# A change to a kernel

A Trainium2 kernel in Tile for eight cores. Each change is traced through the code before it is run; then its result is given, and at the end why.

## The inputs

From the reference program:

~~~python
D_MODEL = 2048
BATCH = 1
SEQ = 256
DEPTH = 1
SSD_HEADS = 32
SSD_HEAD_DIM = 64
SSD_WIDTH = SSD_HEADS * SSD_HEAD_DIM
SSD_GROUPS = 8
SSD_STATE = 128
SSD_CONV = 4
SSD_CHUNK = 128
SSD_XBC = SSD_WIDTH + 2 * SSD_GROUPS * SSD_STATE
SSD_NORM_EPS = 1e-5
S5_GROUP_CH = 16
S5_GROUPS = 64
S5_WIDTH = S5_GROUPS * S5_GROUP_CH
S5_STATE = 64
RWKV_HEADS = 16
RWKV_HEAD_DIM = 64
RWKV_WIDTH = RWKV_HEADS * RWKV_HEAD_DIM
RWKV_LORA = 64
RWKV_LNX_EPS = 64e-5
N_BRANCHES = 3
COL_SIZES = (SSD_WIDTH, SSD_XBC, SSD_HEADS, S5_WIDTH, S5_WIDTH, 4 * RWKV_WIDTH, RWKV_LORA, RWKV_LORA, N_BRANCHES * D_MODEL)
IN_COLS = sum(COL_SIZES)
DEEPNORM_ALPHA = (2 * DEPTH) ** 0.25
DEEPNORM_BETA = (8 * DEPTH) ** -0.25
LN_EPS = 1e-5
kernel_name = 'hybrid_ssd_s5_rwkv7_gated_deepnorm'
~~~

The reference program's inputs, by name, type and shape, before any split over the cores:

~~~text
x: bfloat16 [1, 256, 2048]
w_in: bfloat16 [1, 2048, 18592]
ssd_conv_w: bfloat16 [1, 4, 4096]
ssd_conv_b: bfloat16 [1, 4096]
ssd_dt_bias: bfloat16 [1, 32]
ssd_a_log: bfloat16 [1, 32]
ssd_d: bfloat16 [1, 32]
ssd_norm_w: bfloat16 [1, 2048]
s5_lambda_re: bfloat16 [1, 64, 64]
s5_lambda_im: bfloat16 [1, 64, 64]
s5_log_dt: bfloat16 [1, 64]
s5_b_re: bfloat16 [1, 64, 64, 16]
s5_b_im: bfloat16 [1, 64, 64, 16]
s5_c_re: bfloat16 [1, 64, 16, 64]
s5_c_im: bfloat16 [1, 64, 16, 64]
s5_d: bfloat16 [1, 1024]
s5_w_glu: bfloat16 [1, 1024, 1024]
s5_b_glu: bfloat16 [1, 1024]
rwkv_mu: bfloat16 [1, 4, 1024]
rwkv_mu_lora: bfloat16 [1, 2, 64]
rwkv_w0: bfloat16 [1, 1024]
rwkv_w2: bfloat16 [1, 64, 1024]
rwkv_a0: bfloat16 [1, 1024]
rwkv_a2: bfloat16 [1, 64, 1024]
rwkv_k_k: bfloat16 [1, 1024]
rwkv_k_a: bfloat16 [1, 1024]
rwkv_r_k: bfloat16 [1, 16, 64]
rwkv_lnx_w: bfloat16 [1, 1024]
rwkv_lnx_b: bfloat16 [1, 1024]
gate_b: bfloat16 [1, 3, 2048]
w_branch_a: bfloat16 [1, 2048, 2048]
w_branch_b: bfloat16 [1, 1024, 2048]
w_branch_c: bfloat16 [1, 1024, 2048]
w_out: bfloat16 [1, 2048, 2048]
ln_g: bfloat16 [1, 2048]
ln_b: bfloat16 [1, 2048]
~~~

## The kernel

This version passes the check below. Parts that the changes do not touch are left out, as marked.

~~~python
import numpy as np
import ml_dtypes
from concourse import mybir
import concourse.bass as bass
BF = mybir.dt.bfloat16
F32 = mybir.dt.float32
ACT = mybir.ActivationFunctionType
ALU = mybir.AluOpType
ADD, MUL, SUB, MAX, MIN, POW = ALU.add, ALU.mult, ALU.subtract, ALU.max, ALU.min, ALU.pow
OFF_Z, OFF_X, OFF_B, OFF_C, OFF_DT = 0, 2048, 4096, 5120, 6144
OFF_U, OFF_ZB, OFF_R, OFF_LORA, OFF_G = 6176, 7200, 8224, 12320, 12448
ALPHA = 2.0 ** 0.25
NW4 = 14
ALL = ("core_a", "core_b", "hbm")
def input_shard_spec():
    return {
        "ssd_dt_bias": (None, ALL), "ssd_a_log": (None, ALL), "ssd_d": (None, ALL),
        "ssd_norm_w": (None, ALL),
        "s5_lambda_re": (None, ALL, None), "s5_lambda_im": (None, ALL, None), "s5_log_dt": (None, ALL),
        "s5_b_re": (None, ALL, None, None), "s5_b_im": (None, ALL, None, None),
        "s5_c_re": (None, ALL, None, None), "s5_c_im": (None, ALL, None, None),
        "s5_d": (None, ALL), "s5_w_glu": (None, None, ALL), "s5_b_glu": (None, ALL),
        "rwkv_mu": (None, None, ALL), "rwkv_w0": (None, ALL), "rwkv_w2": (None, None, ALL),
        "rwkv_a0": (None, ALL), "rwkv_a2": (None, None, ALL), "rwkv_k_k": (None, ALL),
        "rwkv_k_a": (None, ALL), "rwkv_r_k": (None, ALL, None),
        "rwkv_lnx_w": (None, ALL), "rwkv_lnx_b": (None, ALL),
        "gate_b": (None, None, ALL),
        "w_branch_a": (None, None, ALL), "w_branch_b": (None, None, ALL), "w_branch_c": (None, None, ALL),
        "w_out": (None, None, ALL), "ln_g": (None, ALL), "ln_b": (None, ALL),
    }
def _masks():
    i = np.arange(128)[:, None]
    j = np.arange(128)[None, :]
    b64 = (i // 64) == (j // 64)
    b8 = (i // 8) == (j // 8)
    m = {}
    m["ident"] = i == j
    m["m8T"] = b8 & (i < j)
    m["m8"] = b8 & (j < i)
    m["mpp"] = b64 & ~b8 & (j < i)
    m["sT"] = b64 & (i < j)
    m["iT"] = b64 & (i <= j)
    m["tri"] = i <= j
    m["ones"] = np.ones((128, 128))
    m["strict"] = i > j
    m["b64"] = b64
    m["iota"] = np.broadcast_to(np.arange(256), (128, 256))
    g8 = np.arange(8)[None, None, :]
    m["bsel"] = (g8 == 2 * np.arange(4)[None, :, None] + (np.arange(128) // 64)[:, None, None]).reshape(128, 32)
    m["hsel"] = np.stack([np.arange(128) < 64, np.arange(128) >= 64], axis=1)
    names = list(m)
    at = dict(zip(names, np.cumsum([0] + [m[n].shape[1] for n in names])))
    at["end"] = sum(m[n].shape[1] for n in names)
    return at, {n: m[n].shape[1] for n in names}, np.concatenate([m[n].astype(np.float32) for n in names], axis=1).astype(ml_dtypes.bfloat16)
def kernel(tc, ins, outs):
    nc = tc.nc
    V, S, G, T, SP = nc.vector, nc.scalar, nc.gpsimd, nc.tensor, nc.sync
    pid = nc.sync.partition_id()
    pid_a = nc.gpsimd.partition_id()
    m_at, m_w, mk = _masks()
    masks_d = nc.inline_tensor(mk, name="mask_table")
    import contextlib
    with contextlib.ExitStack() as es:
        P1 = es.enter_context(tc.tile_pool(name="p1", bufs=1))
        WP = es.enter_context(tc.tile_pool(name="wp", bufs=1))
        PS = es.enter_context(tc.psum_pool(name="ps", bufs=1))
        TAGS = {}
        for tag, bufs, nms in (
                ("f1", 12, "kinv_y kinv_n yrs_y yrs_n grs_y grs_n x2_0_a x2_1_a B2_a C2_a e_n e_ex kkn kp bv du ys zc xm_f kx_f rx_f vx_f zc_f zbs_th zs2_0_th zs2_1_th x2_0_t x2_1_t B2_t C2_t tw lw cx kf kk0 kinv b2 y2 yrs yn tg grs yf yc0 zct"),
                ("hop", 20, "N8 N8T F FT Q0 S2 S2T Gm GT S4T T8T E ET Qa E2 E2T Qb E4T Qc"),
                ("t2", 7, "dar ysd vr vi ra ra2 sr si mf mf2 hf xal cbk bbk"),
                ("irb", 2, "ir0b ir1b ir2b"),
                ("t4", 2, "rt_a rt_k bu DA")):
            for n in nms.split():
                TAGS[n] = (tag, bufs)
                if tag == "hop":
                    TAGS[n + "_0"] = TAGS[n + "_1"] = (tag, bufs)
        def tl(shape, dt=BF, name="t"):
            if name in TAGS:
                tag, bufs = TAGS[name]
                return P1.tile(shape, dt, name=name, tag=tag, bufs=bufs)
            return P1.tile(shape, dt, name=name)
        def w4(shape, name):
            return WP.tile(shape, BF, name=name, tag="w4", bufs=NW4)
        PSB = {"ms": 2, "pj": 3, "rw": 3}
        def psum(kind, shape, dt=F32, bufs=None):
            kind = {"big": "ms", "rh": "rw"}.get(kind, kind)
            return PS.tile(shape, dt, name=kind, tag=kind, bufs=PSB[kind])
        big = []
        def load(out, in_, window=3):
            ins_ = SP.dma_start(out=out, in_=in_)
            if len(big) >= window:
                tc.add_manual_dep(ins_.ins, big[-window].ins.name,
                                  mybir.DependencyInfo(mybir.DependencyClass.Sync, mybir.DependencyReason.DATA),
                                  reason="load window")
            big.append(ins_)
            return ins_
        rst = tl([128, 256], F32, name="rst")
        G.memset(rst[:], 1.0)
        for c in range(4):
            G.memset(rst[:, 64 * c:64 * c + 1], 0.0)
        mt = tl([128, m_at["end"]], name="masks")
        S.dma_start(out=mt[:], in_=masks_d[:, :])
        M = {n: mt[:, m_at[n]:m_at[n] + m_w[n]] for n in m_w}
        ident = M["ident"]
        xs_ = []
        for a in range(2):
            t = w4([128, 2048], "x_sb%d" % a)
            load(out=t[:], in_=ins["x"][0][a * 128:(a + 1) * 128, :])
            xs_.append(t)
        st = tl([64, 128], name="stage")
        V.memset(st[:], 0.0)
        cw, cb_ = ins["ssd_conv_w"][0], ins["ssd_conv_b"]
        def row(eng, r0, n, src):
            eng.dma_start(out=st[r0:r0 + n, :], in_=src)
        row(S, 28, 1, ins["rwkv_mu_lora"][0].rearrange("a b -> (a b)").unsqueeze(0))
        row(S, 24, 4, ins["rwkv_mu"][0])
        for r, nme in ((29, "rwkv_w0"), (30, "rwkv_a0"), (31, "rwkv_k_k")):
            row(S, r, 1, ins[nme][:, :])
        st5 = tl([16, 128], name="stage_s5")
        V.memset(st5[:], 0.0)
        ldt2 = tl([4, 2], name="ldt2")
        dd2 = tl([2, 2], name="dd2")
        bre = tl([128, 4, 16], name="bre")
        bim = tl([128, 4, 16], name="bim")
        cre = tl([128, 64], name="cre")
        cim = tl([128, 64], name="cim")
        dtba = tl([128, 2, 4], name="dtba")
        stl = tl([64, 128], name="stage_late")
        V.memset(stl[:], 0.0)
        wl2 = tl([128, 128], name="wl2")
        def rowl(r0, n, src):
            G.dma_start(out=stl[r0:r0 + n, :], in_=src)
        G.dma_start(out=ldt2[:], in_=ins["s5_log_dt"][0].rearrange("(i g) -> i g", g=2))
        G.dma_start(out=dtba[:, 0, :], in_=ins["ssd_dt_bias"][0].partition_broadcast(128))
        G.dma_start(out=dtba[:, 1, :], in_=ins["ssd_a_log"][0].partition_broadcast(128))
        G.dma_start(out=st5[0:4, :], in_=ins["s5_lambda_re"][0].rearrange("(i g) p -> i (g p)", g=2))
        G.dma_start(out=st5[4:8, :], in_=ins["s5_lambda_im"][0].rearrange("(i g) p -> i (g p)", g=2))
        G.dma_start(out=st5[8:9, :], in_=ins["s5_d"][:, :])
        G.dma_start(out=bre[:], in_=ins["s5_b_re"][0].rearrange("(i g) p h -> (g p) i h", g=2))
        G.dma_start(out=bim[:], in_=ins["s5_b_im"][0].rearrange("(i g) p h -> (g p) i h", g=2))
        G.dma_start(out=cre[:], in_=ins["s5_c_re"][0].rearrange("g h p -> (g h) p"))
        G.dma_start(out=cim[:], in_=ins["s5_c_im"][0].rearrange("g h p -> (g h) p"))
        row(G, 32, 1, ins["rwkv_k_a"][:, :])
        row(G, 33, 1, ins["rwkv_r_k"][0].rearrange("a b -> (a b)").unsqueeze(0))
        G.dma_start(out=wl2[0:64, :], in_=ins["rwkv_w2"][0])
        G.dma_start(out=wl2[64:128, :], in_=ins["rwkv_a2"][0])
        for t in range(2):
            rowl(4 * t, 4, cw[:, bass.ds(pid_a * 256 + t * 128, 128)])
        rowl(8, 4, cw[:, bass.ds(pid_a * 128 + 2048, 128)])
        rowl(12, 4, cw[:, bass.ds(pid_a * 128 + 3072, 128)])
        rowl(16, 2, cb_[0][bass.ds(pid_a * 256, 256)].rearrange("(t c) -> t c", c=128))
        rowl(18, 1, cb_[:, bass.ds(pid_a * 128 + 2048, 128)])
        rowl(19, 1, cb_[:, bass.ds(pid_a * 128 + 3072, 128)])
        G.dma_start(out=dd2[:], in_=ins["ssd_d"][0].rearrange("(i g) -> i g", g=2))
        rowl(20, 2, ins["ssd_norm_w"][0].rearrange("(t c) -> t c", c=128))
        rowl(36, 6, ins["gate_b"][0].rearrange("b (t c) -> (b t) c", c=128))
        for r, nme in ((23, "s5_b_glu"), (34, "rwkv_lnx_w"), (35, "rwkv_lnx_b")):
            rowl(r, 1, ins[nme][:, :])
        lngb = tl([128, 2, 256], name="lngb")
        G.dma_start(out=lngb[:, 0, :], in_=ins["ln_g"][0].partition_broadcast(128))
        G.dma_start(out=lngb[:, 1, :], in_=ins["ln_b"][0].partition_broadcast(128))
        w = ins["w_in"][0]
        def wload(name, off, cols, mult, dyn=True):
            o = pid * mult + off if dyn else off
            n = 2048 // cols if cols >= 128 else 16
            ts = []
            for s in range(16 // min(n, 16)):
                t = w4([128, n, cols], name + str(s)) if cols >= 128 else tl([128, n, cols], name=name)
                load(out=t[:],
                             in_=w[s * n * 128:(s + 1) * n * 128, bass.ds(o, cols)].rearrange("(j p) c -> p j c", p=128))
                ts.append(t)
            return lambda j, c0=0, c1=cols: ts[j // n][:, j % n, c0:c1]
        w_dt = wload("w_dt", OFF_DT, 4, 4)
        w_lora = wload("w_lora", OFF_LORA, 128, 0, dyn=False)
        w_k = wload("w_k", OFF_R + 1024, 128, 128)
        w_v = wload("w_v", OFF_R + 2048, 128, 128)
# ... lines 178 to 187 left out
        w_g = [wload("w_g%d" % b, OFF_G + b * 2048, 256, 256) for b in range(3)]
        def wrows(src, nj, name):
            src = src.rearrange("(j p) c -> p j c", p=128)
            ts = []
            for s in range(nj // 8):
                t = w4([128, 8, 256], name + str(s))
                load(out=t[:], in_=src[:, s * 8:(s + 1) * 8, :])
                ts.append(t)
            return lambda j, c0=0, c1=256: ts[j // 8][:, j % 8, c0:c1]
        wbr = {nme: wrows(ins["w_branch_" + nme][0], nj, "wb" + nme) for nme, nj in (("a", 16), ("b", 8), ("c", 8))}
        wo = wrows(ins["w_out"][0], 16, "wo")
# ... lines 199 to 203 left out
        yc_all = tl([128, 8, 256], name="yc_all")
        mg_all = tl([128, 8, 512], name="mg_all")
        st_all = tl([128, 8, 8], name="st_all")
        o_all = tl([128, 8, 512], name="o_all")
        shared = [yg_all, ya_all, yb_all, yc_all, mg_all, st_all, o_all]
        cc = es.enter_context(tc.collective(replica_groups=[list(range(8))],
                                            shared_outs=[t[:] for t in shared], sems=7))
        sems = list(cc.sems)
        def bcast(k, mine):
            inc = cc.remote_dma_broadcast_einops(shared[k][:], mine, remote_sem=sems[k], repeat="R p f -> S p R f")
            cc.wait_inc(sems[k], inc, acquire=[shared[k][:]])
        LATE = (set(range(24)) - {22}) | {34, 35} | set(range(36, 42))
        prm = tl([128, 64], F32, name="prm")
        prml = tl([128, 64], F32, name="prml")
        der = tl([128, 32], F32, name="der")
        derl = tl([128, 32], F32, name="derl")
        prm5 = tl([128, 16], F32, name="prm5")
        pldt = tl([128, 4], F32, name="pldt")
        S5R = {22: 8, 42: 0, 46: 4}
        def col(r, n=1):
            if r in S5R:
                return prm5[:, S5R[r]:S5R[r] + n]
            return (prml if r in LATE else prm)[:, r:r + n]
        dcol = lambda r, n=1: (derl if r >= 9 else der)[:, r:r + n]
        def early_params():
            pst = psum("rw", [128, 64], BF)
            T.transpose(pst[:], st[:], ident[0:64, 0:64])
            V.tensor_copy(prm[:], pst[:])
            V.tensor_scalar(dcol(0, 5), col(24, 5), -1.0, 1.0, MUL, ADD)
            V.tensor_scalar(dcol(5, 2), col(29, 2), 0.5, None, MUL)
            V.tensor_scalar(dcol(7), col(32), 0.5, None, MUL)
            V.tensor_scalar(dcol(8), col(32), -0.5, 1.0, MUL, ADD)
        def late_params():
            ps_ = psum("ms", [128, 64], BF, bufs=2)
            T.transpose(ps_[:], stl[:], ident[0:64, 0:64])
            V.tensor_copy(prml[:], ps_[:])
            V.tensor_scalar(dcol(9), col(23), 0.5, None, MUL)
            V.tensor_scalar(dcol(10, 6), col(36, 6), 0.5, None, MUL)
            V.tensor_scalar(dcol(18, 2), col(20, 2), 0.5, None, MUL)
            d2b = tl([2, 2, 64], name="d2b")
            V.tensor_copy(d2b[:], dd2[:].unsqueeze(2).to_broadcast([2, 2, 64]))
            pst2 = psum("big", [128, 2], BF)
            T.transpose(pst2[:], d2b[:].rearrange("p a b -> p (a b)"), ident[0:2, 0:2])
            V.tensor_scalar(derl[:, 16:18], pst2[:], 0.5, None, MUL)
        def s5_params():
            ps_ = psum("big", [128, 16], BF)
            T.transpose(ps_[:], st5[:], ident[0:16, 0:16])
            V.tensor_copy(prm5[:], ps_[:])
            l2b = tl([4, 2, 64], name="l2b")
            V.tensor_copy(l2b[:], ldt2[:].unsqueeze(2).to_broadcast([4, 2, 64]))
            ps2 = psum("big", [128, 4], BF)
            T.transpose(ps2[:], l2b[:].rearrange("p a b -> p (a b)"), ident[0:4, 0:4])
            V.tensor_copy(pldt[:], ps2[:])
        es.enter_context(tc.manual_schedule(engines={mybir.EngineType.PE}))
        xT = tl([128, 16, 256], name="xT")
        for g4 in range(4):
            px = psum("big", [128, 4, 256], BF)
            for j in range(4):
                for a in range(2):
                    T.transpose(px[:, j, a * 128:(a + 1) * 128],
                                xs_[a][:, (g4 * 4 + j) * 128:(g4 * 4 + j + 1) * 128], ident)
            if g4 % 2:
                S.copy(xT[:, g4 * 4:g4 * 4 + 4, :], px[:])
            else:
                V.tensor_copy(xT[:, g4 * 4:g4 * 4 + 4, :], px[:])
        early_params()
        def proj(wt, ct=0):
            p = psum("pj", [128, 256])
            for j in range(16):
                T.matmul(p[:], wt(j, ct * 128, ct * 128 + 128), xT[:, j, :], start=(j == 0), stop=(j == 15))
            return p
        def act(out, in_, f=ACT.Identity, **kw):
            return S.activation(out, in_, f, **kw)
        I32 = mybir.dt.int32
        def rsqrt(x, name):
            y = tl(list(x.shape), F32, name=name + "_y")
            t = tl(list(x.shape), F32, name=name + "_n")
            V.tensor_scalar(y[:].bitcast(I32), x.bitcast(I32), 1, None, ALU.logical_shift_right)
            V.tensor_scalar(y[:].bitcast(I32), y[:].bitcast(I32), -1, 0x5f3759df, MUL, ADD)
            for k in range(2):
                V.tensor_tensor(t[:], y[:], y[:], MUL)
                V.scalar_tensor_tensor(t[:], t[:], -0.5, x, MUL, MUL)
                V.scalar_tensor_tensor(x if k else y[:], t[:], 1.5, y[:], ADD, MUL)
        def inv_root(sqs, sel, mul, add, out_kind, lo=None):
            n = sel.shape[-1]
            ps_ = psum(out_kind, [128, 2, n])
            for a in range(2):
                for k, sq in enumerate(sqs):
                    T.matmul(ps_[:, a, :], sq[:, a * 128:(a + 1) * 128], sel, start=(k == 0), stop=(k == len(sqs) - 1))
            rnm = "ir%d" % len(inv_names)
            inv_names.append(rnm)
            x = tl([128, 2, n], F32, name=rnm)
            if lo:
                V.tensor_scalar(x[:], ps_[:], mul, None, MAX)
            else:
                V.tensor_scalar(x[:], ps_[:], mul, add, MUL, ADD)
            rsqrt(x[:], rnm)
            xb = tl([128, 2, 128], F32, name=rnm + "b")
            V.tensor_copy(xb[:].rearrange("p a (n w) -> p a n w", n=n), x[:].unsqueeze(3).to_broadcast([128, 2, n, 128 // n]))
            po = psum(out_kind, [128, 256])
            for a in range(2):
                T.matmul(po[:, a * 128:(a + 1) * 128], xb[:, a, :], identf[:], start=True, stop=True)
            return po
        inv_names = []
        identf = tl([128, 128], F32, name="identf")
        V.tensor_copy(identf[:], ident)
        def shifted(wt, r, name, dt=BF):
            p = proj(wt)
            t = tl([128, 256], F32, name=name + "_f")
            act(t[:], p[:], ACT.Copy, scale=dcol(r - 24))
            o = tl([128, 256], dt, name=name)
            V.scalar_tensor_tensor(o[:, 1:256], p[:, 0:255], col(r), t[:, 1:256], MUL, ADD)
            V.tensor_copy(o[:, 0:1], t[:, 0:1])
            return o
        def silu2(p, name):
            th = tl([128, 256], F32, name=name + "_th")
            act(th[:], p, ACT.Tanh, scale=0.5)
            o = tl([128, 256], F32, name=name)
            V.scalar_tensor_tensor(o[:], th[:], 1.0, p, ADD, MUL)
            return o
        def two(name):
            return [tl([128, 2, 128], name="%s_%d" % (name, h)) for h in range(2)]
        def bc(m, n):
            return m.unsqueeze(1).to_broadcast([128, n, 128])
        def pairp(h, lt, rtile):
            p = psum("rh", [128, 2, 128])
            hs = slice(64 * h, 64 * h + 64)
            for pr in range(2):
                ts = slice(128 * pr, 128 * pr + 128)
                T.matmul(p[:, pr, :], lt[hs, ts], rtile[hs, ts], start=True, stop=True)
            return p
        def tokmaj(src):
            p = psum("rh", [128, 2, 128], BF)
            for pr in range(2):
                T.transpose(p[:, pr, :], src[:, 128 * pr:128 * pr + 128], ident)
            return p
        def hop(terms, name, eng):
            o = two(name)
            pp = psum("rh", [128, 2, 2, 128])
            for h in range(2):
                p = pp[:, h]
                for pr in range(2):
                    for k, (l, r_) in enumerate(terms):
                        T.matmul(p[:, pr, :], ident if l is None else l[h][:, pr, :], r_[h][:, pr, :],
                                 start=(k == 0), stop=(k == len(terms) - 1))
                if eng is S:
                    S.copy(o[h][:], p)
                else:
                    V.tensor_copy(o[h][:], p)
            return o
        def conv(p, tile, name):
            acc = tl([128, 256], F32, name=name + "_a")
            act(acc[:], p[:], scale=col(4 * tile + 3), bias=col(16 + tile))
            for k in (2, 1, 0):
                d = 3 - k
                V.scalar_tensor_tensor(acc[:, d:256], p[:, 0:256 - d], col(4 * tile + k), acc[:, d:256], MUL, ADD)
            th = tl([128, 256], F32, name=name + "_t")
            act(th[:], acc[:], ACT.Tanh, scale=0.5)
            o = tl([128, 256], name=name)
            V.scalar_tensor_tensor(o[:], th[:], 1.0, acc[:], ADD, MUL)
            return o
        pdt = psum("ms", [128, 2, 4], bufs=2)
        for a in range(2):
            for j in range(16):
# ... lines 368 to 371 left out
        V.scalar_tensor_tensor(dtn[:], dth[:], -1.0, dth[:], MUL, MIN)
        act(dtn[:], dtn[:], ACT.Exp)
        act(dtn[:], dtn[:], ACT.Ln, bias=1.0)
        dts = tl([128, 2, 4], F32, name="dts")
        V.scalar_tensor_tensor(dts[:], dth[:], 0.0, dtn[:], MAX, ADD)
        alog = tl([128, 4], F32, name="alog")
        act(alog[:], dtba[:, 1, :], ACT.Exp)
        da = tl([128, 2, 4], F32, name="da")
        V.scalar_tensor_tensor(da[:], dts[:], -1.0, alog[:].unsqueeze(1).to_broadcast([128, 2, 4]), MUL, MUL)
        dahl = tl([128, 2, 2, 4], name="dahl")
        V.tensor_copy(dahl[:, 0], da[:])
        V.tensor_tensor(dahl[:, 1], da[:], dahl[:, 0], SUB)
        DA = tl([128, 2, 2, 4, 128], name="DA")
        for hl in range(2):
            for t in range(2):
                V.tensor_tensor(DA[:, hl, t], bc(M["strict"], 4),
                                dahl[:, hl, t, :].unsqueeze(2).to_broadcast([128, 4, 128]), MUL)
        dar = tl([128, 2, 4, 128], name="dar")
        for hl in range(2):
            V.tensor_copy(dar[:, hl], dahl[:, hl, 1, :].unsqueeze(2).to_broadcast([128, 4, 128]))
        xm = shifted(w_lora, 28, "xm")
        act(xm[0:64, :], xm[0:64, :], ACT.Tanh)
        pw = psum("rw", [128, 256])
        T.matmul(pw[:], wl2[0:64, :], xm[0:64, :], start=True, stop=True)
        tw = tl([128, 256], F32, name="tw")
        act(tw[:], pw[:], ACT.Tanh, scale=0.5, bias=dcol(5))
        pa = psum("rw", [128, 256])
        T.matmul(pa[:], wl2[64:128, :], xm[64:128, :], start=True, stop=True)
        ta_ = tl([128, 256], F32, name="ta_")
        act(ta_[:], pa[:], ACT.Tanh, scale=0.5, bias=dcol(6))
        C1 = -0.5 * float(np.exp(-0.5))
        lw = tl([128, 256], F32, name="lw")
        V.tensor_scalar(lw[:], tw[:], C1, C1, MUL, ADD)
        cs = tl([128, 256], F32, name="cs")
        V.tensor_tensor_scan(cs[:], rst[:], lw[:], 0.0, MUL, ADD)
        ei = tl([128, 4, 65], F32, name="ei")
        V.memset(ei[:, :, 0:1], 1.0)
        e_n = tl([128, 256], F32, name="e_n")
        ch = lambda t: t.rearrange("p (c l) -> p c l", c=4)
        act(ei[:, :, 1:65], ch(cs[:]), ACT.Exp)
        act(e_n[:], cs[:], ACT.Exp, scale=-1.0)
        e_in, e_ex = ei[:, :, 1:65], ei[:, :, 0:64]
        kf = tl([128, 256], F32, name="kf")
        act(kf[:], ta_[:], scale=dcol(7), bias=dcol(8))
        s5_params()
        lre, lim, ldt = col(42, 4), col(46, 4), pldt[:]
        s5 = tl([128, 24, 4], F32, name="s5p")
        q = lambda k: s5[:, k, :]
        (DT, XX, TH, MAG, MM1, ANG, KK, RR, SN, CS, CM1, SI, LRM1, LI, DEN, QR, QI, T1, T2) = range(19)
        phi = q(19)
        S.activation(q(DT), ldt, ACT.Exp)
        V.tensor_tensor(q(XX), lre, q(DT), MUL)
        V.tensor_tensor(q(ANG), lim, q(DT), MUL)
        V.tensor_scalar(q(KK), q(ANG), float(1 / (2 * np.pi)), 12582912.0, MUL, ADD)
        V.tensor_scalar(q(KK), q(KK), 12582912.0, None, SUB)
        V.scalar_tensor_tensor(q(RR), q(KK), -6.28125, q(ANG), MUL, ADD)
        V.scalar_tensor_tensor(q(RR), q(KK), -float(2 * np.pi - 6.28125), q(RR), MUL, ADD)
        V.tensor_scalar(phi, q(RR), 0.5, None, MUL)
        V.tensor_scalar(phi, phi, -1.5707963, 1.5707963, MAX, MIN)
        S.activation(q(SN), phi, ACT.Sin)
        V.tensor_scalar(phi, phi, 1.5707963, 3.1415925, ADD, MIN)
        S.activation(q(CS), phi, ACT.Sin)
        V.scalar_tensor_tensor(q(CM1), q(SN), -2.0, q(SN), MUL, MUL)
        V.scalar_tensor_tensor(q(SI), q(SN), 2.0, q(CS), MUL, MUL)
        turn = tl([128, 4], F32, name="turn")
        V.tensor_scalar(turn[:], q(RR), float(1 / (2 * np.pi)), None, MUL)
        rt_a = tl([128, 4, 256], F32, name="rt_a")
        rt_k = tl([128, 4, 256], F32, name="rt_k")
        V.tensor_tensor(rt_a[:], M["iota"].unsqueeze(1).to_broadcast([128, 4, 256]),
                        turn[:].unsqueeze(2).to_broadcast([128, 4, 256]), MUL)
        V.tensor_scalar(rt_k[:], rt_a[:], 12582912.0, None, ADD)
        V.scalar_tensor_tensor(rt_a[:], rt_k[:], 12582912.0, rt_a[:], SUB, SUB)
        rcb = tl([128, 4, 256], name="rcb")
        rsb = tl([128, 4, 256], name="rsb")
        S.activation(rsb[:], rt_a[:], ACT.Sin, scale=-6.283185)
        S.activation(rt_k[:], rt_a[:], ACT.Sin, scale=3.1415925)
        S.activation(rt_k[:], rt_k[:], ACT.Square)
        V.tensor_scalar(rcb[:], rt_k[:], -2.0, 1.0, MUL, ADD)
        S.activation(q(TH), q(XX), ACT.Tanh, scale=0.5)
        V.tensor_scalar(q(T1), q(TH), -1.0, 1.0, MUL, ADD)
        V.reciprocal(q(T1), q(T1))
        V.scalar_tensor_tensor(q(MAG), q(TH), 1.0, q(T1), ADD, MUL)
        V.scalar_tensor_tensor(q(MM1), q(TH), 2.0, q(T1), MUL, MUL)
        V.tensor_tensor(q(T1), q(MAG), q(CM1), MUL)
        V.tensor_tensor(q(LRM1), q(T1), q(MM1), ADD)
        V.tensor_tensor(q(LI), q(MAG), q(SI), MUL)
        V.tensor_tensor(q(T1), lre, lre, MUL)
        V.tensor_tensor(q(T2), lim, lim, MUL)
        V.tensor_tensor(q(DEN), q(T1), q(T2), ADD)
        V.reciprocal(q(DEN), q(DEN))
        V.tensor_tensor(q(T1), q(LRM1), lre, MUL)
        V.tensor_tensor(q(T2), q(LI), lim, MUL)
        V.tensor_tensor(q(T1), q(T1), q(T2), ADD)
        V.tensor_tensor(q(QR), q(T1), q(DEN), MUL)
        V.tensor_tensor(q(T1), q(LI), lre, MUL)
        V.tensor_tensor(q(T2), q(LRM1), lim, MUL)
        V.tensor_tensor(q(T1), q(T1), q(T2), SUB)
        V.tensor_tensor(q(QI), q(T1), q(DEN), MUL)
        tri2 = mt[:, m_at["tri"]:m_at["tri"] + 256]
        Lm = tl([128, 4, 384], name="Lm")
        for h in range(4):
            p = psum("ms", [128, 384], bufs=2)
            for cols, t, rhs, rest in ((slice(0, 128), 0, M["tri"], False), (slice(128, 256), 0, M["ones"], True),
                                       (slice(256, 384), 1, M["tri"], False)):
                terms = [(DA[:, hl, t, h, :], rhs) for hl in range(2)]
                if rest:
                    terms += [(dar[:, hl, h, :], M["tri"]) for hl in range(2)]
                for k, (l, r_) in enumerate(terms):
                    T.matmul(p[:, cols], l, r_, start=(k == 0), stop=(k == len(terms) - 1))
            act(Lm[:, h, :], p[:], ACT.Exp)
        kx = shifted(w_k, 25, "kx")
        kk0 = tl([128, 256], F32, name="kk0")
        V.tensor_scalar(kk0[:], kx[:], col(31), None, MUL)
        ksq = tl([128, 256], name="ksq")
        act(ksq[:], kk0[:], ACT.Square)
        kinv = inv_root([ksq], M["hsel"], 1e-24, None, "rw", lo=True)
        kkn = tl([128, 256], F32, name="kkn")
        V.tensor_tensor(kkn[:], kk0[:], kinv[:], MUL)
        at = tl([128, 256], name="at")
        V.scalar_tensor_tensor(ch(at[:]), ch(kkn[:]), -1.0, e_ex, MUL, MUL)
        b2 = tl([128, 256], F32, name="b2")
        V.scalar_tensor_tensor(b2[:], ta_[:], 1.0, kkn[:], ADD, MUL)
        bt = tl([128, 256], name="bt")
        V.scalar_tensor_tensor(bt[:], b2[:], 0.5, e_n[:], MUL, MUL)
        kp = tl([128, 256], F32, name="kp")
        V.tensor_tensor(kp[:], kx[:], kf[:], MUL)
        kt = tl([128, 256], name="kt")
        V.tensor_tensor(kt[:], kp[:], e_n[:], MUL)
        bb = tl([128, 2, 4, 16], F32, name="bb")
        t1, t2 = tl([128, 4, 16], F32, name="bt1"), tl([128, 4, 16], F32, name="bt2")
        qr = q(QR).unsqueeze(2).to_broadcast([128, 4, 16])
        qi = q(QI).unsqueeze(2).to_broadcast([128, 4, 16])
        V.tensor_tensor(t1[:], bre[:], qr, MUL)
        V.tensor_tensor(t2[:], bim[:], qi, MUL)
        V.tensor_tensor(bb[:, 0], t1[:], t2[:], SUB)
        V.tensor_tensor(t1[:], bim[:], qr, MUL)
        V.tensor_tensor(t2[:], bre[:], qi, MUL)
        V.tensor_tensor(bb[:, 1], t1[:], t2[:], ADD)
        bbk = tl([128, 2, 4, 8, 16], name="bbk")
        cbk = tl([128, 2, 8, 64], name="cbk")
        bsel = M["bsel"].rearrange("p (i g) -> p i g", i=4)
        for ri in range(2):
            V.tensor_tensor(bbk[:, ri], bb[:, ri].unsqueeze(2).to_broadcast([128, 4, 8, 16]),
                            bsel.unsqueeze(3).to_broadcast([128, 4, 8, 16]), MUL)
        gsel = tl([128, 2, 8], F32, name="gsel")
        V.tensor_reduce(gsel[:, 0], ident.rearrange("p (g h) -> p g h", h=16), mybir.AxisListType.X, ADD)
        V.tensor_scalar(gsel[:, 1], gsel[:, 0], -1.0, None, MUL)
        for ri, src in ((0, cre), (1, cim)):
            V.tensor_tensor(cbk[:, ri], src[:].unsqueeze(1).to_broadcast([128, 8, 64]),
                            gsel[:, ri].unsqueeze(2).to_broadcast([128, 8, 64]), MUL)
        BT = tl([128, 2, 4, 128], name="BT")
        CT = tl([128, 2, 4, 128], name="CT")
        for ri in range(2):
            pb = psum("ms", [128, 4, 128], BF, bufs=2)
            for i in range(4):
                T.transpose(pb[:, i, :], bbk[:, ri, i].rearrange("p a b -> p (a b)"), ident)
            S.copy(BT[:, ri], pb[:])
            pc = psum("ms", [128, 4, 128], BF, bufs=2)
            for i in range(4):
                T.transpose(pc[:, i, :], cbk[:, ri, 2 * i:2 * i + 2].rearrange("p a b -> p (a b)"), ident)
            S.copy(CT[:, ri], pc[:])
        N8, N8T, Npp, AkT, RbT, RkT, Q0, F, FT = (two(n) for n in ("N8", "N8T", "Npp", "AkT", "RbT", "RkT", "Q0", "F", "FT"))
        for h in range(2):
# ... lines 535 to 538 left out
            V.tensor_tensor(Npp[h][:], p[:], bc(M["mpp"], 2), MUL)
            V.tensor_tensor(F[h][:], N8[h][:], bc(ident, 2), ADD)
            V.tensor_tensor(FT[h][:], N8T[h][:], bc(ident, 2), ADD)
        vx = shifted(w_v, 26, "vx")
        Vt = tl([128, 2, 128], name="Vt")
        Bt = tl([128, 2, 128], name="Bt")
# ... lines 545 to 561 left out
        for ri in range(2):
            for i2 in range(2):
                p = psum("ms", [128, 2, 256], bufs=2)
                for ii in range(2):
                    T.matmul(p[:, ii, :], BT[:, ri, i2 * 2 + ii, :], ub[:], start=True, stop=True)
                S.copy(bu[:, ri, i2 * 2:i2 * 2 + 2, :], p[:])
        vr = tl([128, 4, 256], name="vr")
# ... lines 569 to 578 left out
        GT = hop([(S2, FT), (None, FT)], "GT", V)
        S4T = hop([(S2, S2T)], "S4T", V)
        for h in range(2):
            p = psum("rh", [128, 2, 64])
            for pr in range(2):
                T.matmul(p[:, pr, :], AkT[h][:, pr, :], Vt[:, pr, 64 * h:64 * h + 64], start=True, stop=True)
            S.copy(Q0[h][:, :, 64:128], p[:])
        sr = tl([128, 4, 256], name="sr")
# ... lines 587 to 591 left out
        T8T = hop([(Gm, S4T), (None, GT)], "T8T", V)
        rx = shifted(w_r, 24, "rx")
        rt = tl([128, 256], name="rt")
        V.tensor_tensor(ch(rt[:]), ch(rx[:]), e_in, MUL)
        rk = tl([128, 256], name="rk")
        V.scalar_tensor_tensor(rk[:], rx[:], col(33), kp[:], MUL, MUL)
# ... lines 598 to 603 left out
        E = hop([(T8T, Npp)], "E", S)
        ET = hop([(Npp, T8T)], "ET", V)
# ... lines 606 to 622 left out
        x2.append(conv(proj(w_x, 1), 1, "x2_1"))
        p = psum("ms", [128, 256], bufs=2)
        for i in range(4):
            T.matmul(p[:], CT[:, 0, i, :], xr[:, i, :], start=(i == 0), stop=False)
        for i in range(4):
            T.matmul(p[:], CT[:, 1, i, :], xi[:, i, :], start=False, stop=(i == 3))
        ys = tl([128, 256], F32, name="ys")
        V.tensor_tensor(ys[:], p[:], du[:], ADD)
        y2 = tl([128, 256], F32, name="y2")
        act(y2[:], ys[:], ACT.Square)
        V.tensor_scalar(y2[:], y2[:], 0.044715, 1.0, MUL, ADD)
        V.tensor_tensor(y2[:], y2[:], ys[:], MUL)
        act(y2[:], y2[:], ACT.Tanh, scale=0.7978845608028654)
        yg2 = tl([128, 256], name="yg2")
        V.scalar_tensor_tensor(yg2[:], y2[:], 1.0, ys[:], ADD, MUL)
# ... lines 638 to 643 left out
        for h in range(2):
            p = psum("rh", [128, 2, 128])
            for pr in range(2):
                T.matmul(p[:, pr, :], E4T[h][:, pr, :], Qc[h][:, pr, :], start=True, stop=False)
                T.matmul(p[:, pr, :], ident, Qc[h][:, pr, :], start=False, stop=True)
            V.tensor_copy(Wd[:, :, h, :], p[:, :, 0:64])
            S.copy(Ud[:, :, h, :], p[:, :, 64:128])
        fl = lambda t, rows, pr: t[rows, pr].rearrange("p a b -> p (a b)")
        MZ = []
        for c2 in range(2):
            rows = slice(64 * c2, 64 * c2 + 64)
            n = 2 - c2
            p = psum("rw", [128, 2, 2, 128])
            for pr in range(n):
                T.matmul(p[:, pr, 0, :], fl(Wd, rows, pr), Bt[rows, pr, :], start=True, stop=True)
                T.matmul(p[:, pr, 1, :], Bt[rows, pr, :], fl(Ud, rows, pr), start=True, stop=False)
                T.matmul(p[:, pr, 1, :], Kt[rows, pr, :], Vt[rows, pr, :], start=False, stop=True)
            o = tl([128, 2, 2, 128], name="MZ%d" % c2)
            V.tensor_tensor(o[:, 0:n].rearrange("p a b c -> p (a b) c"), p[:, 0:n].rearrange("p a b c -> p (a b) c"),
# ... lines 663 to 665 left out
        Rbar = tl([128, 2, 128], name="Rbar")
        p = psum("rw", [128, 2, 128])
        for h in range(2):
            for pr in range(2):
                T.matmul(p[64 * h:64 * h + 64, pr, :], Wd[:, pr, h, :], RbT[h][:, pr, :], start=True, stop=True)
        V.tensor_tensor(Rbar[:], p[:], rt[:].rearrange("p (a b) -> p a b", a=2), ADD)
        Sc = [None]
# ... lines 673 to 689 left out
        V.scalar_tensor_tensor(cbm[:, 256:384], p[:, 256:384], 0.25, M["tri"], MUL, MUL)
# ... lines 691 to 806 left out
        AX = mybir.AxisListType.X
# ... lines 808 to 835 left out
~~~

## The check

Each version is built for the chip and then run in the instruction-level simulator with its race detector on. The run must end, and the outputs must be finite and agree with the reference within bounds. A version can fail by a data race, a semaphore race, a deadlock, NaN or inf, wrong values, a read of memory that it has not written, or a refusal by the build. The simulator fills memory that was never written with NaN and refuses most reads of bytes that still belong to an earlier tile. Tile gives a tile its slot at its first write; tiles of one tag take their slots in the order in which the code first writes them, while other ready work may be reordered; a deadlock over slots is found when the kernel is built. The race detector takes semaphore waits and drains, with what follows from them, as order. Queue order serves between TensorE's matmuls and transposes, except in the row-tile case below; on another engine it does not order a compute instruction's write after an earlier compute instruction's read, whatever the distance. It also counts as data races, when nothing orders them, two engines on one PSUM bank and 32-partition quadrant, reads included; two matmuls from different row tiles of one tiling mode into one bank and quadrant; and two Pool instructions in which different Q7 cores both read or both write the same 16 partitions, the cores being counted from each operand's start partition. A wait on an engine's compute instruction covers its earlier compute instructions. Most reads of SBUF or PSUM bytes last written under another tensor's name are refused, padding included.

## Change 1, to the kernel above

~~~diff
--- before.py
+++ after.py
@@ -100,11 +100,12 @@
         for c in range(4):
             G.memset(rst[:, 64 * c:64 * c + 1], 0.0)
         mt = tl([128, m_at["end"]], name="masks")
-        S.dma_start(out=mt[:], in_=masks_d[:, :])
         M = {n: mt[:, m_at[n]:m_at[n] + m_w[n]] for n in m_w}
         ident = M["ident"]
         xs_ = []
         for a in range(2):
+            if a:
+                SP.dma_start(out=mt[:], in_=masks_d[:, :])
             t = w4([128, 2048], "x_sb%d" % a)
             load(out=t[:], in_=ins["x"][0][a * 128:(a + 1) * 128, :])
             xs_.append(t)
@@ -114,9 +115,10 @@
         def row(eng, r0, n, src):
             eng.dma_start(out=st[r0:r0 + n, :], in_=src)
         row(S, 28, 1, ins["rwkv_mu_lora"][0].rearrange("a b -> (a b)").unsqueeze(0))
-        row(S, 24, 4, ins["rwkv_mu"][0])
         for r, nme in ((29, "rwkv_w0"), (30, "rwkv_a0"), (31, "rwkv_k_k")):
             row(S, r, 1, ins[nme][:, :])
+        row(S, 24, 4, ins["rwkv_mu"][0])
+        stm = tl([2, 128], name="stage_mid")
         st5 = tl([16, 128], name="stage_s5")
         V.memset(st5[:], 0.0)
         ldt2 = tl([4, 2], name="ldt2")
@@ -131,20 +133,20 @@
         wl2 = tl([128, 128], name="wl2")
         def rowl(r0, n, src):
             G.dma_start(out=stl[r0:r0 + n, :], in_=src)
-        G.dma_start(out=ldt2[:], in_=ins["s5_log_dt"][0].rearrange("(i g) -> i g", g=2))
         G.dma_start(out=dtba[:, 0, :], in_=ins["ssd_dt_bias"][0].partition_broadcast(128))
         G.dma_start(out=dtba[:, 1, :], in_=ins["ssd_a_log"][0].partition_broadcast(128))
+        G.dma_start(out=ldt2[:], in_=ins["s5_log_dt"][0].rearrange("(i g) -> i g", g=2))
         G.dma_start(out=st5[0:4, :], in_=ins["s5_lambda_re"][0].rearrange("(i g) p -> i (g p)", g=2))
         G.dma_start(out=st5[4:8, :], in_=ins["s5_lambda_im"][0].rearrange("(i g) p -> i (g p)", g=2))
-        G.dma_start(out=st5[8:9, :], in_=ins["s5_d"][:, :])
+        row(G, 32, 1, ins["rwkv_k_a"][:, :])
+        G.dma_start(out=wl2[0:64, :], in_=ins["rwkv_w2"][0])
+        G.dma_start(out=wl2[64:128, :], in_=ins["rwkv_a2"][0])
         G.dma_start(out=bre[:], in_=ins["s5_b_re"][0].rearrange("(i g) p h -> (g p) i h", g=2))
         G.dma_start(out=bim[:], in_=ins["s5_b_im"][0].rearrange("(i g) p h -> (g p) i h", g=2))
         G.dma_start(out=cre[:], in_=ins["s5_c_re"][0].rearrange("g h p -> (g h) p"))
         G.dma_start(out=cim[:], in_=ins["s5_c_im"][0].rearrange("g h p -> (g h) p"))
-        row(G, 32, 1, ins["rwkv_k_a"][:, :])
-        row(G, 33, 1, ins["rwkv_r_k"][0].rearrange("a b -> (a b)").unsqueeze(0))
-        G.dma_start(out=wl2[0:64, :], in_=ins["rwkv_w2"][0])
-        G.dma_start(out=wl2[64:128, :], in_=ins["rwkv_a2"][0])
+        G.dma_start(out=stm[0:1, :], in_=ins["s5_d"][:, :])
+        G.dma_start(out=stm[1:2, :], in_=ins["rwkv_r_k"][0].rearrange("a b -> (a b)").unsqueeze(0))
         for t in range(2):
             rowl(4 * t, 4, cw[:, bass.ds(pid_a * 256 + t * 128, 128)])
         rowl(8, 4, cw[:, bass.ds(pid_a * 128 + 2048, 128)])
@@ -219,10 +221,14 @@
         derl = tl([128, 32], F32, name="derl")
         prm5 = tl([128, 16], F32, name="prm5")
         pldt = tl([128, 4], F32, name="pldt")
-        S5R = {22: 8, 42: 0, 46: 4}
+        S5R = {42: 0, 46: 4}
+        MID = {22: 0, 33: 1}
+        prmm = tl([128, 2], F32, name="prmm")
         def col(r, n=1):
             if r in S5R:
                 return prm5[:, S5R[r]:S5R[r] + n]
+            if r in MID:
+                return prmm[:, MID[r]:MID[r] + n]
             return (prml if r in LATE else prm)[:, r:r + n]
         dcol = lambda r, n=1: (derl if r >= 9 else der)[:, r:r + n]
         def early_params():
@@ -245,6 +251,10 @@
             pst2 = psum("big", [128, 2], BF)
             T.transpose(pst2[:], d2b[:].rearrange("p a b -> p (a b)"), ident[0:2, 0:2])
             V.tensor_scalar(derl[:, 16:18], pst2[:], 0.5, None, MUL)
+        def mid_params():
+            ps_ = psum("big", [128, 2], BF)
+            T.transpose(ps_[:], stm[:], ident[0:2, 0:2])
+            V.tensor_copy(prmm[:], ps_[:])
         def s5_params():
             ps_ = psum("big", [128, 16], BF)
             T.transpose(ps_[:], st5[:], ident[0:16, 0:16])
@@ -254,7 +264,7 @@
             ps2 = psum("big", [128, 4], BF)
             T.transpose(ps2[:], l2b[:].rearrange("p a b -> p (a b)"), ident[0:4, 0:4])
             V.tensor_copy(pldt[:], ps2[:])
-        es.enter_context(tc.manual_schedule(engines={mybir.EngineType.PE}))
+        es.enter_context(tc.manual_schedule(engines={mybir.EngineType.PE, mybir.EngineType.Activation}))
         xT = tl([128, 16, 256], name="xT")
         for g4 in range(4):
             px = psum("big", [128, 4, 256], BF)
@@ -497,6 +507,7 @@
         V.tensor_tensor(kp[:], kx[:], kf[:], MUL)
         kt = tl([128, 256], name="kt")
         V.tensor_tensor(kt[:], kp[:], e_n[:], MUL)
+        mid_params()
         bb = tl([128, 2, 4, 16], F32, name="bb")
         t1, t2 = tl([128, 4, 16], F32, name="bt1"), tl([128, 4, 16], F32, name="bt2")
         qr = q(QR).unsqueeze(2).to_broadcast([128, 4, 16])
~~~

### Trace

1. The diff, in order.
 - The mask-table DMA moves from `S` to `SP`, between the two `x_sb` loads. Tile `masks`, outside the `big` window list.
 - `row(S, 24, 4, ...)` moves behind rows 29 to 31. New tile `stage_mid`, [2, 128] BF.
 - The Pool DMAs are reordered. `s5_d` goes to `stm[0:1]` instead of `st5[8:9]`, and `rwkv_r_k` to `stm[1:2]` instead of `st[33]`.
 - `S5R` loses 22. `MID` and `prmm` [128, 2] F32 are added, and `col` gains a branch.
 - New `mid_params`: one PSUM tile of tag `ms`, one transpose, one VectorE copy.
 - `manual_schedule` now names Activation besides PE.
 - `mid_params()` is called after `kt` and before `bb`.

2. Mask DMA. Could a reader of `ident` run before the table lands? `mt` is allocated above, and the DMA is traced in the trip a=1 of the loop. The first printed readers are the xT transposes and `early_params`, far below; the slices in `M` are only views. The write precedes every printed read in the trace, so each read gets a dependency on its completion. The page on DMA says ordering comes only from the completion semaphore, and Tile emits that wait. The load window counts `big`, which this DMA never enters: `big` still holds x0, x1, w_dt in that order. The mask DMA needs no slot held by anything later, so SP cannot stall on it. Closed.

3. Rows of `st`. After the change, rows 24 to 27, 28, 29, 30 and 31 come from `S`, and row 32 from `G`. Row 33 is no longer filled. Is it read unwritten? `V.memset(st[:], 0.0)` covers all 64 rows before the DMAs, so the transpose reads zeros there. `der` uses rows 24 to 28, 29 to 30 and 32, all still loaded. Issue order among the row DMAs does not matter: the rows are disjoint, and the memset precedes each in code.

4. Row 8 of `st5`. It is now zero from `V.memset(st5[:], 0.0)`. `prm5[:, 8]` becomes zero, and `col(22)` no longer points there. `col(42, 4)` gives columns 0:4 and `col(46, 4)` gives 4:8, both loaded by the two lambda DMAs of 4 rows each. `T.transpose(ps_[:], st5[:], ident[0:16, 0:16])` stays legal and finite.

5. Is `stm` fully written without a memset? `s5_d` has 1024 channels sharded by eight, so `ins["s5_d"][:, :]` is [1, 128] and fills row 0. `rwkv_r_k` is 16 heads by 64; per core 2 by 64, flattened to 128, fills row 1. Both rows of 128 are written, and the transpose reads exactly [2, 128]. A DMA destination at partition 1 is nothing new: `st` rows 29 and 33 were loaded in the same way. No unwritten byte is read.

6. `mid_params` operands. The input is [2, 128], the identity [2, 2], the output [128, 2] BF in PSUM. The page on PSUM warns that a transpose of 2-byte elements writes slots in pairs and that an odd count zeroes a neighbour. Here the count is 2 and the tile begins a bank, so the pair is one aligned word. VectorE then reads [128, 2] BF from PSUM and writes F32 to SBUF; that page allows reads of any dtype. `prmm` is full after one copy.

7. Are the columns mapped right? Transposing puts row 0 in column 0 and row 1 in column 1. `MID = {22: 0, 33: 1}` gives `s5_d` for 22 and `r_k` for 33. The `MID` test stands before the `LATE` test, and 33 is not in `LATE`. Do multi-column calls cross 22 or 33? The printed ones are `col(24, 5)`, `col(29, 2)`, `col(36, 6)`, `col(20, 2)`, and the last covers 20 and 21 only. `col(23)` remains in `prml`. The numbers match.

8. Are `col(22)` and `col(33)` used before `mid_params()`? `col(33)` is printed in `rk`, after `rx`, well below. `col(22)` is not printed; its product would feed `du`, which is first printed in `V.tensor_tensor(ys[:], p[:], du[:], ADD)`. The lines defining `du` are left out. The input projection `ub` is first printed in the `bu` loop behind `vx`, also after the new call. Nothing printed reads `col(22)` earlier.

9. Tag `ms`, two slots. Before the new call come four `p` tiles of the Lm loop, each read by one Exp. The new tile takes the slot of the third, the next `pb` that of the fourth, and `pc` follows once the V copy has released the new one. In the PE order the transpose sits after kx's chain and before the BT transposes. The V copy depends on that transpose only, so release needs nothing later. No cycle over slots arises here. PE reaching this transpose waits for `stm`, whose DMAs are on Pool behind loads that need no result of PE. Closed as to hang.

10. Activation in code order. Can an in-order ACT wait on something that a later ACT instruction must provide? Data dependencies run only backwards in code, so they cannot. Slots could: an ACT first write of tile n+bufs ahead of the last reader of tile n. For tag `f1`, 12 slots, the printed first writes up to `vx_f` are `xm_f`, `tw`, `lw`, `e_n`, `kf`, `kx_f`, `kk0`, `kkn`, `b2`, `kp`, `vx_f`. That is 11, so no reuse occurs up to `vx_f`. The thirteenth would take the slot of `xm_f`, whose readers finished inside `shifted`. `e_n` ends at `kt`, `kf` at `kp`; `kp` lives to `rk`.

11. Other tags with tiles that ACT reads or writes. `pj` tiles taken in `shifted` or `conv` are read there by ACT and then V. `rw` tiles are written by PE, already in code order, and are emptied soon by the printed ScalarE and VectorE lines behind them: `hop` writes each half of `pp`, then copies it. `t4`: `DA` is read by the Lm matmuls, and `rt_a` and `rt_k` by the Sin and Square lines, before `bu` would reuse a slot. `rt_a` and `rt_k` come before the Lm loop with `DA` first: DA takes slot 0, `rt_a` slot 1, `rt_k` must wait for `DA`. `DA`'s last readers are the Lm matmuls, printed after the rt lines. Does this make a cycle with ACT in order?

12. Following that question: `rt_k` is first written by VectorE in `V.tensor_scalar(rt_k[:], rt_a[:], ...)`, which waits until all four Lm groups of PE have read `DA`. Those groups write `p` of tag `ms` with two slots, so groups h=2 and h=3 wait for `act(Lm[:, h, :], p[:], ACT.Exp)` of h=0 and h=1. Those Exps stand in code after `S.activation(rsb[:], rt_a[:], ...)` and after `S.activation(rt_k[:], rt_a[:], ACT.Sin, scale=3.1415925)`. ACT must now keep code order. The `rsb` Sin reads `rt_a` after the V line that uses `rt_k` (`V.scalar_tensor_tensor(rt_a[:], rt_k[:], ...)`), so it waits for `rt_k`. So Exp h=0 waits for the `rsb` Sin, that for `rt_k`, that for `DA`'s release, that for Lm h=3, that for an `ms` slot, that for Exp h=0. A closed ring.

13. Do the slot counts hold? TAGS lists `("t4", 2, "rt_a rt_k bu DA")`, and `tl` passes `bufs=2`. `DA` is first written in the VectorE loop before `xm`, before `rt_a`. `PSB` gives `ms` 2. `DA` is one tile holding all four h, so it is released only after h=3. Before the change ACT was free to run the Exps ahead of the `rsb` Sin, which opened the ring; PE needs no result of the Sin for the Lm matmuls. With Activation under `manual_schedule` that freedom goes.

14. Weighing. The data movement of steps 2 to 9 closes. The ring of steps 12 and 13 does not depend on timing, provided `manual_schedule` fixes ACT's code order. It is found when the schedule over slots is built, before any value is computed. The forecast is a deadlock over tag `t4` at `rt_k`.

Verdict before the run: it deadlocks (chance of passing: 5 in 100).

### Result

The version deadlocked.

~~~text
concourse.bass_interp.DeadlockException: Deadlock detected!
Tile ms_469 (needed by I-470, InstMatmult from kernel.py::490) is waiting for a slot of tag 'ms' (without tag= or offset=, a tile's tag is its name) of pool 'ps' (bufs=2); all of that tag's slots are held by ms_449, ms_459.
Tile rt_k_418 (needed by I-420, InstTensorScalarPtr from kernel.py::452) is waiting for a slot of tag 't4' of pool 'p1' (bufs=2); all of that tag's slots are held by DA_342, rt_a_417.
Tile w_g10_203 (needed by I-204, InstDMACopy from kernel.py::91) is waiting for a slot of tag 'w4' of pool 'wp' (bufs=14); all of that tag's slots are held by w_B0_185, w_C0_187, w_g00_199, w_g01_201, w_k0_173, w_r0_179, w_rz0_189, w_u0_177, w_v0_175, w_x0_181, w_x1_183, w_z0_191, w_z1_193, w_zb0_195.
If the tiles on a line above must be live at the same time, raise bufs= for their tag or give some of them another tag.
Core 0, ins I-206, InstDMACopy from kernel.py::91 deadlocked waiting for instruction I-204, InstDMACopy from kernel.py::91 to start in instruction I-206
Core 0, ins I-208, InstDMACopy from kernel.py::91 deadlocked waiting for instruction I-206, InstDMACopy from kernel.py::91 to start in instruction I-208
Core 0, ins I-216, InstDMACopy from kernel.py::91 deadlocked waiting for instruction I-214, InstDMACopy from kernels/tile_own_1338f603
~~~

## Trying a fix

Step 12 found it: I-420 wants rt_k_418 while DA_342 and rt_a_417 hold t4; I-470 wants ms_469 while ms_449 and ms_459, groups h=0 and h=1, hold ms. The repair must put the Exps before the rotation Sins; moving the Lm loop keeps Activation ordered and adds no slot.

~~~diff
--- before.py
+++ after.py
@@ -431,4 +431,15 @@
         phi = q(19)
         S.activation(q(DT), ldt, ACT.Exp)
+        Lm = tl([128, 4, 384], name="Lm")
+        for h in range(4):
+            p = psum("ms", [128, 384], bufs=2)
+            for cols, t, rhs, rest in ((slice(0, 128), 0, M["tri"], False), (slice(128, 256), 0, M["ones"], True),
+                                       (slice(256, 384), 1, M["tri"], False)):
+                terms = [(DA[:, hl, t, h, :], rhs) for hl in range(2)]
+                if rest:
+                    terms += [(dar[:, hl, h, :], M["tri"]) for hl in range(2)]
+                for k, (l, r_) in enumerate(terms):
+                    T.matmul(p[:, cols], l, r_, start=(k == 0), stop=(k == len(terms) - 1))
+            act(Lm[:, h, :], p[:], ACT.Exp)
         V.tensor_tensor(q(XX), lre, q(DT), MUL)
         V.tensor_tensor(q(ANG), lim, q(DT), MUL)
@@ -479,15 +490,4 @@
         V.tensor_tensor(q(QI), q(T1), q(DEN), MUL)
         tri2 = mt[:, m_at["tri"]:m_at["tri"] + 256]
-        Lm = tl([128, 4, 384], name="Lm")
-        for h in range(4):
-            p = psum("ms", [128, 384], bufs=2)
-            for cols, t, rhs, rest in ((slice(0, 128), 0, M["tri"], False), (slice(128, 256), 0, M["ones"], True),
-                                       (slice(256, 384), 1, M["tri"], False)):
-                terms = [(DA[:, hl, t, h, :], rhs) for hl in range(2)]
-                if rest:
-                    terms += [(dar[:, hl, h, :], M["tri"]) for hl in range(2)]
-                for k, (l, r_) in enumerate(terms):
-                    T.matmul(p[:, cols], l, r_, start=(k == 0), stop=(k == len(terms) - 1))
-            act(Lm[:, h, :], p[:], ACT.Exp)
         kx = shifted(w_k, 25, "kx")
         kk0 = tl([128, 256], F32, name="kk0")
~~~

The four Exps now precede the rotation Sins in Activation's order and need only DA, dar and masks, all written earlier. Lm can finish, DA is released and rt_k starts. PE order stays the same, since no PE instruction is passed, and no byte is added. The risk is a second slot ring that in-order Activation closes in left-out lines; the printed tags show none, so passing is more likely than not. Chance of passing: 77 in 100.

The patched version passed the check.

The run confirms that no second slot ring lay in the left-out lines. The patch cures the fault for the check, though it was not run on a chip. Activation stays ordered and PE's order is unchanged, but the `phi` and rotation Sins now stand behind the four Exps, and so behind the Lm matmuls. The try's claim that the Exps "need only DA, dar and masks" is false: their matmuls also need `ms` slots. Nor is it true that a repair "must put the Exps before the rotation Sins": by the printed code a third slot for `t4` would let `rt_k` start and open this ring too, though it takes more SBUF and was not run.

## Why change 1 failed

The deciding rule: with a tag full, a first write waits for a release, and no step towards that release may stand, on an engine kept in code order, behind an instruction that waits for that write. The two slots of `t4` come from `TAGS`, and the fixed ScalarE order from `manual_schedule`. Before the change the same lines stood, but ScalarE could run the Exps ahead of the `rsb` Sin.

On a chip. The build stops while the instructions are being ordered, so no program exists and nothing reaches a chip.

The trace in hindsight. The forecast was right, by the real cause. Step 12 decided it, with step 13's slot counts. Its link "Lm h=3, that for an `ms` slot, that for Exp h=0" is shortened but holds: the tile of h=2, `ms_469` in the message, waits for the slot that the Exp of h=0 frees, and h=3 stands behind h=2 in PE's order.

Step 14's proviso that `manual_schedule` fixes ACT's code order was a guess. The deadlock bears it out, and so does the patched version, which keeps the setting and passes with only the Lm loop moved. Step 7's list of the printed multi-column calls omits `col(42, 4)` and `col(46, 4)`, which step 4 had covered and which touch neither 22 nor 33. Step 8 rested on left-out lines for `du` and `ub`; the patched version's pass agrees with it. The trace named no second fault, and none showed.

To carry over. When an engine is newly put under manual schedule, follow each few-slot tag in code order: check that no instruction of that engine waits, itself or through another engine, for a slot whose release needs a later instruction of the same engine, through PSUM slots too.
